# Feed-forward blocks: which down-projections use the seven-product scheme, how many block pairs of the last one run early, where the shared products are folded in, and how many weight splits use an accumulating DMA

A Trainium2 kernel in Tile, reviewed for correctness before it was run.

## The reference

~~~python
import math
import jax, jax.numpy as jnp
from jax import lax
import numpy as np
D_MODEL = 1024
BATCH = 1
SEQ = 256
DEPTH = 2
N_A_LAYERS = DEPTH // 2
N_B_LAYERS = DEPTH - N_A_LAYERS
D_FF = 2816
MOBA_HEADS = 16
MOBA_HEAD_DIM = D_MODEL // MOBA_HEADS
MOBA_BLOCK = 256
MOBA_TOPK = 3
MOBA_Q_CHUNK = 64
REL_BUCKETS = 32
REL_MAX_DIST = 128
MLA_HEADS = 16
MLA_Q_LORA = 384
MLA_KV_LORA = 256
MLA_NOPE = 64
MLA_ROPE = 32
MLA_V = 64
MLA_QK = MLA_NOPE + MLA_ROPE
ATTN_Q_BLOCK = 128
ROPE_BASE = 10000.0
EPS = 1e-6
NEG = -1e30
kernel_name = "yoco_moba_mla_macaron_adaln"
def rms_norm(x, g):
    xf = x.astype(jnp.float32)
    y = xf * lax.rsqrt(jnp.mean(xf * xf, axis=-1, keepdims=True) + EPS)
    return (y * g.astype(jnp.float32)).astype(x.dtype)
def modulate(h, shift, scale):
    return h * (1 + scale[:, None, :]) + shift[:, None, :]
def swiglu(h, w_gate, w_up, w_down):
    return (jax.nn.silu(h @ w_gate) * (h @ w_up)) @ w_down
def t5_bucket(rel):
    n = jnp.maximum(rel, 0)
    max_exact = REL_BUCKETS // 2
    nf = jnp.maximum(n, 1).astype(jnp.float32)
    large = max_exact + (jnp.log(nf / max_exact) / math.log(REL_MAX_DIST / max_exact)
                         * (REL_BUCKETS - max_exact)).astype(jnp.int32)
    large = jnp.minimum(large, REL_BUCKETS - 1)
    return jnp.where(n < max_exact, n, large)
def rope(x, positions):
    half = x.shape[-1] // 2
    inv = ROPE_BASE ** (-jnp.arange(half, dtype=jnp.float32) / half)
    ang = positions.astype(jnp.float32)[..., None] * inv
    cos = jnp.cos(ang)[:, :, None, :]
    sin = jnp.sin(ang)[:, :, None, :]
    x1 = x[..., :half].astype(jnp.float32)
    x2 = x[..., half:].astype(jnp.float32)
    out = jnp.concatenate([x1 * cos - x2 * sin, x2 * cos + x1 * sin], axis=-1)
    return out.astype(x.dtype)
def moba_attention(h, w_qkv, q_g, k_g, w_o, rel_bias, positions):
    B, S, _ = h.shape
    H, Dh, L = MOBA_HEADS, MOBA_HEAD_DIM, MOBA_BLOCK
    qkv = (h @ w_qkv).reshape(B, S, 3, H, Dh)
    q = rms_norm(qkv[:, :, 0], q_g).transpose(0, 2, 1, 3)
    k = rms_norm(qkv[:, :, 1], k_g)
    v = qkv[:, :, 2]
    nb = -(-S // L)
    pad = nb * L - S
    kb = jnp.pad(k, ((0, 0), (0, pad), (0, 0), (0, 0))).reshape(B, nb, L, H, Dh).transpose(0, 3, 1, 2, 4)
    vb = jnp.pad(v, ((0, 0), (0, pad), (0, 0), (0, 0))).reshape(B, nb, L, H, Dh).transpose(0, 3, 1, 2, 4)
    pos_p = jnp.pad(positions, ((0, 0), (0, pad)), mode="edge")
    kmean = jnp.mean(kb.astype(jnp.float32), axis=3)
    gate = jnp.einsum("bhsd,bhnd->bhsn", q.astype(jnp.float32), kmean)
    q_index = jnp.arange(S)
    q_blk = q_index // L
    past = jnp.arange(nb)[None, :] < q_blk[:, None]
    gate = jnp.where(past, gate, -jnp.inf)
    k_sel = min(MOBA_TOPK, nb)
    _, sel = lax.top_k(gate, k_sel)
    own = jnp.broadcast_to(q_blk[None, None, :, None], (B, H, S, 1)).astype(sel.dtype)
    idx = jnp.concatenate([sel, own], axis=-1)
    nslot = k_sel + 1
    slot_valid = jnp.concatenate([jnp.arange(k_sel)[None, :] < q_blk[:, None],
                                  jnp.ones((S, 1), dtype=bool)], axis=-1)
    QC = MOBA_Q_CHUNK
    nc = S // QC
    qs = q.reshape(B, H, nc, QC, Dh).transpose(2, 0, 1, 3, 4)
    idxs = idx.reshape(B, H, nc, QC, nslot).transpose(2, 0, 1, 3, 4)
    qis = q_index.reshape(nc, QC)
    qps = positions.reshape(B, nc, QC).transpose(1, 0, 2)
    svs = slot_valid.reshape(nc, QC, nslot)
    b4 = jnp.arange(B)[:, None, None, None]
    h4 = jnp.arange(H)[None, :, None, None]
    b5 = b4[..., None]
    h5 = h4[..., None]
    bias_t = rel_bias.T
    scale = Dh ** -0.5
    def chunk(args):
        qc, ic, qi, qp, sv = args
        kg = kb[b4, h4, ic]
        vg = vb[b4, h4, ic]
        kidx = ic[..., None] * L + jnp.arange(L)
        kpos = pos_p[b5, kidx]
        bias = bias_t[h5, t5_bucket(qp[:, None, :, None, None] - kpos)]
        s = jnp.einsum("bhqd,bhqnkd->bhqnk", qc, kg).astype(jnp.float32) * scale + bias.astype(jnp.float32)
        mask = (kidx <= qi[None, None, :, None, None]) & sv[None, None, :, :, None]
        s = jnp.where(mask, s, NEG)
        p = jax.nn.softmax(s.reshape(B, H, QC, nslot * L), axis=-1).reshape(s.shape).astype(vg.dtype)
        return jnp.einsum("bhqnk,bhqnkd->bhqd", p, vg)
    o = lax.map(chunk, (qs, idxs, qis, qps, svs))
    o = o.transpose(1, 0, 3, 2, 4).reshape(B, S, H * Dh)
    return o @ w_o
def causal_block_attention(q, k, v, scale):
    B, S, H, D = q.shape
    nq = S // ATTN_Q_BLOCK
    qb = q.reshape(B, nq, ATTN_Q_BLOCK, H, D).transpose(1, 0, 2, 3, 4)
    kpos = jnp.arange(S)
    def one(args):
        qi, start = args
        s = jnp.einsum("bqhd,bkhd->bhqk", qi, k).astype(jnp.float32) * scale
        mask = kpos[None, :] <= (start + jnp.arange(ATTN_Q_BLOCK))[:, None]
        s = jnp.where(mask, s, NEG)
        p = jax.nn.softmax(s, axis=-1).astype(v.dtype)
        return jnp.einsum("bhqk,bkhd->bqhd", p, v)
    o = lax.map(one, (qb, jnp.arange(nq) * ATTN_Q_BLOCK))
    return o.transpose(1, 0, 2, 3, 4).reshape(B, S, H, v.shape[-1])
def mla_shared_kv(x, c_act, kv_ada_w, kv_ada_b, kv_norm_g, w_dkv, kv_a_norm_g, w_uk, w_uv, k_g, positions):
    B, S, _ = x.shape
    shift, scale = jnp.split(c_act @ kv_ada_w + kv_ada_b, 2, axis=-1)
    hs = modulate(rms_norm(x, kv_norm_g), shift, scale)
    ckv_kpe = hs @ w_dkv
    ckv = rms_norm(ckv_kpe[..., :MLA_KV_LORA], kv_a_norm_g)
    kpe = ckv_kpe[..., MLA_KV_LORA:]
    k_nope = (ckv @ w_uk).reshape(B, S, MLA_HEADS, MLA_NOPE)
    v = (ckv @ w_uv).reshape(B, S, MLA_HEADS, MLA_V)
    k = jnp.concatenate([k_nope, jnp.broadcast_to(kpe[:, :, None, :], (B, S, MLA_HEADS, MLA_ROPE))], axis=-1)
    k = rms_norm(k, k_g)
    k = jnp.concatenate([k[..., :MLA_NOPE], rope(k[..., MLA_NOPE:], positions)], axis=-1)
    return k, v
def mla_attention(h, w_dq, q_a_norm_g, w_uq, q_g, w_o, k, v, positions):
    B, S, _ = h.shape
    q = (rms_norm(h @ w_dq, q_a_norm_g) @ w_uq).reshape(B, S, MLA_HEADS, MLA_QK)
    q = rms_norm(q, q_g)
    q = jnp.concatenate([q[..., :MLA_NOPE], rope(q[..., MLA_NOPE:], positions)], axis=-1)
    o = causal_block_attention(q, k, v, MLA_QK ** -0.5)
    return o.reshape(B, S, MLA_HEADS * MLA_V) @ w_o
def setup_inputs(seed: int = 0) -> dict:
    key = jax.random.key(seed)
    ks = iter(jax.random.split(key, 32))
    D, F = D_MODEL, D_FF
    NA, NB = N_A_LAYERS, N_B_LAYERS
    def nrm(shape, fan_in, mult=1.0):
        return jax.random.normal(next(ks), shape, jnp.float32) * (mult * fan_in ** -0.5)
    def gain(shape):
        return 1.0 + 0.02 * jax.random.normal(next(ks), shape, jnp.float32)
    def small(shape, s=0.02):
        return s * jax.random.normal(next(ks), shape, jnp.float32)
    x = jax.random.normal(next(ks), (BATCH, SEQ, D), jnp.float32)
    c = jax.random.normal(next(ks), (BATCH, D), jnp.float32)
    offsets = jax.random.randint(next(ks), (BATCH,), 0, 1024, dtype=jnp.int32)
    positions = offsets[:, None] + jnp.arange(SEQ, dtype=jnp.int32)[None, :]
    return {
        "x": x,
        "c": c,
        "positions": positions,
        "ada_w": nrm((DEPTH, D, 9 * D), D, 0.5),
        "ada_b": small((DEPTH, 9 * D)),
        "norm_g": gain((DEPTH, 3, D)),
        "ffn_w_gate": nrm((DEPTH, 2, D, F), D),
        "ffn_w_up": nrm((DEPTH, 2, D, F), D),
        "ffn_w_down": nrm((DEPTH, 2, F, D), F),
        "rel_bias": small((REL_BUCKETS, MOBA_HEADS), 0.5),
        "moba_w_qkv": nrm((NA, D, 3 * MOBA_HEADS * MOBA_HEAD_DIM), D),
        "moba_q_g": gain((NA, MOBA_HEAD_DIM)),
        "moba_k_g": gain((NA, MOBA_HEAD_DIM)),
        "moba_w_o": nrm((NA, MOBA_HEADS * MOBA_HEAD_DIM, D), MOBA_HEADS * MOBA_HEAD_DIM),
        "kv_ada_w": nrm((D, 2 * D), D, 0.5),
        "kv_ada_b": small((2 * D,)),
        "kv_norm_g": gain((D,)),
        "w_dkv": nrm((D, MLA_KV_LORA + MLA_ROPE), D),
        "kv_a_norm_g": gain((MLA_KV_LORA,)),
        "w_uk": nrm((MLA_KV_LORA, MLA_HEADS * MLA_NOPE), MLA_KV_LORA),
        "w_uv": nrm((MLA_KV_LORA, MLA_HEADS * MLA_V), MLA_KV_LORA),
        "mla_k_g": gain((MLA_QK,)),
        "mla_w_dq": nrm((NB, D, MLA_Q_LORA), D),
        "mla_q_a_norm_g": gain((NB, MLA_Q_LORA)),
        "mla_w_uq": nrm((NB, MLA_Q_LORA, MLA_HEADS * MLA_QK), MLA_Q_LORA),
        "mla_q_g": gain((NB, MLA_QK)),
        "mla_w_o": nrm((NB, MLA_HEADS * MLA_V, D), MLA_HEADS * MLA_V),
    }
def reference(x, c, positions, ada_w, ada_b, norm_g, ffn_w_gate, ffn_w_up, ffn_w_down, rel_bias,
              moba_w_qkv, moba_q_g, moba_k_g, moba_w_o, kv_ada_w, kv_ada_b, kv_norm_g, w_dkv,
              kv_a_norm_g, w_uk, w_uv, mla_k_g, mla_w_dq, mla_q_a_norm_g, mla_w_uq, mla_q_g, mla_w_o):
    c_act = jax.nn.silu(c)
    shared_k = None
    shared_v = None
    for layer in range(DEPTH):
        mods = c_act @ ada_w[layer] + ada_b[layer]
        sh1, sc1, g1, sh2, sc2, g2, sh3, sc3, g3 = jnp.split(mods, 9, axis=-1)
        h = modulate(rms_norm(x, norm_g[layer, 0]), sh1, sc1)
        x = x + 0.5 * g1[:, None, :] * swiglu(h, ffn_w_gate[layer, 0], ffn_w_up[layer, 0], ffn_w_down[layer, 0])
        h = modulate(rms_norm(x, norm_g[layer, 1]), sh2, sc2)
        if layer < N_A_LAYERS:
            mix = moba_attention(h, moba_w_qkv[layer], moba_q_g[layer], moba_k_g[layer],
                                 moba_w_o[layer], rel_bias, positions)
        else:
            if layer == N_A_LAYERS:
                shared_k, shared_v = mla_shared_kv(x, c_act, kv_ada_w, kv_ada_b, kv_norm_g, w_dkv,
                                                   kv_a_norm_g, w_uk, w_uv, mla_k_g, positions)
            j = layer - N_A_LAYERS
            mix = mla_attention(h, mla_w_dq[j], mla_q_a_norm_g[j], mla_w_uq[j], mla_q_g[j],
                                mla_w_o[j], shared_k, shared_v, positions)
        x = x + g2[:, None, :] * mix
        h = modulate(rms_norm(x, norm_g[layer, 2]), sh3, sc3)
        x = x + 0.5 * g3[:, None, :] * swiglu(h, ffn_w_gate[layer, 1], ffn_w_up[layer, 1], ffn_w_down[layer, 1])
    return x
_drawn_inputs = setup_inputs
def setup_inputs(seed=0):
    import zlib
    import numpy as np
    out = dict(_drawn_inputs(seed))
    spreads = {}
    factors = {'ada_b': 2.707,
     'norm_g': 8.0,
     'moba_q_g': 8.0,
     'moba_k_g': 8.0,
     'kv_ada_b': 8.0,
     'kv_norm_g': 8.0,
     'kv_a_norm_g': 22.368,
     'mla_k_g': 23.12,
     'mla_q_a_norm_g': 8.0,
     'mla_q_g': 8.0}
    for name, (base, spread) in spreads.items():
        noise = np.random.default_rng([zlib.crc32(name.encode()), seed]).standard_normal(out[name].shape)
        drawn = base * np.exp(spread * noise) if base else spread * noise
        out[name] = __import__('jax').numpy.asarray(drawn.astype(out[name].dtype))
    for name, factor in factors.items():
        out[name] = (out[name] * factor).astype(out[name].dtype)
    return out
~~~

## The kernel before

This version passed the check below.

Parts that the change does not touch are left out, as marked.

~~~python
import bisect
import heapq
import math
import random
from contextlib import ExitStack, contextmanager
import concourse.bass as bass
import concourse.tile as tile
from concourse import mybir
from concourse.masks import make_identity
from concourse._compat import with_exitstack
F32 = mybir.dt.float32
F32R = mybir.dt.float32r
BF16 = mybir.dt.bfloat16
I32 = mybir.dt.int32
AF = mybir.ActivationFunctionType
ALU = mybir.AluOpType
AX = mybir.AxisListType
PSUM = bass.MemoryType.PSUM
DRAM = bass.MemoryType.DRAM
P = 128
D = 1024
KD = D // P
S = 256
NT = S // P
F = 2816
KF = F // P
FB = 512
TAIL = 4
B1 = 7
STEPS = {(0, 1): "4 p p 4 4 2 4", (1, 0): "4 p p 4 4 2 4", (1, 1): "2 4"}
PAIRED = {(0, 1): 12, (1, 0): 12, (1, 1): 0}
EARLY = {(1, 1): {6: 2, 10: 2, 14: 2, 18: 2}}
SLOTS = 10
DMA_AT = [("gate", f) for f in range(8, 22, 4)]
BEFORE = {key: sum(EARLY.get(key, {}).values()) for key in STEPS}
PAIRS = {key: steps.count("p") + BEFORE[key] for key, steps in STEPS.items()}
BY_DMA = [("ffn_w_" + n, (1, 1), f * P) for n, f in DMA_AT]
FIRST_A = 1024
ADDING = 2.2
WHOLE = 2, 0, 0, 0, 0, 0, 0, 0
WARM = 9
FILL = 6
HALVES = 4
LAST = 3, 3, 3, 4.45
TURN = 5
H = 16
DH = 64
GH = 4
NG = H // GH
QL = 384
KVL = 256
RO = 32
HR = RO // 2
QK = 96
EPS = 1e-6
NEG = -1e30
NB = 32
BUCKET_EDGES = [19, 21, 24, 27, 31, 35, 40, 46, 52, 59, 67, 77, 87, 99, 113]
ROPE_INV = [1.0, 0.5623413324356079, 0.3162277638912201, 0.17782793939113617,
# ... lines 60 to 66 left out
MAGIC = 12582912.0
LOOK = 1
LAG = 11
SIDE_TO = 12, 13
ROPE_AT = 19
HOOKS = (3, 7)
CHAIN = 4.5
T_WAIT = 5.6
TQ_WAIT = 5.4
TK_WAIT = 4.6
S_WAIT = 2.4
PT_WAIT = 5.0
AV_WAIT = 2.6
LAT_WAIT = 5.0
G_WAIT = 2.6
BIAS_WAIT = 3.0
MOBA_PACE = 98.0
FFN_PACE = 172.0
NORMS = [(0, 0), (0, 1), (0, 2), (1, 0), (1, 1), (1, 2), "kv"]
NK = KD * len(NORMS)
# ... lines 87 to 94 left out
def down_tiles(wd, steps, first, pairs, before):
    k, j = 0 if first else 2 * pairs, first + 2 * before
    for step in steps.split():
        n = 2 if step == "p" else int(step)
        for cs in ([(0, 512)] if step == "p" else [(0,), (512,)]):
# ... lines 100 to 103 left out
def weight_tiles():
    for layer in range(2):
        for idx in range(2):
            wg, wu, wd = (("ffn_w_" + n, (layer, idx)) for n in ("gate", "up", "down"))
            if (layer, idx) != (0, 0):
                for w in (wg, wu):
                    for k0 in range(0, KD, 4):
                        yield [(*w, 0)], k0, 4, FB
            pair = PAIRED.get((layer, idx))
            for f0 in range(FB if (layer, idx) != (0, 0) else B1 * P, F, S):
                for w in (wg, wu):
                    yield [(*w, f0)], 0, KD, min(S, F - f0)
                for _ in range(EARLY.get((layer, idx), {}).get(f0 // P + 2, 0)):
                    yield [(*wd, 0), (*wd, 512)], pair, 2, 512
                    pair += 2
# ... lines 119 to 146 left out
def lay_out(v):
    import numpy as np
    def tiled(w, kt):
        return w.reshape(kt, P, -1).transpose(1, 0, 2).reshape(-1)
    out = {"w": np.concatenate([
# ... lines 152 to 176 left out
    for n in ("moba_q_g", "moba_k_g"):
        more.append(np.tile(v[n][0], 2)[:, None])
    for g in (v["mla_q_g"][0], v["mla_k_g"]):
        more += [np.concatenate([g[:DH], np.ones(P - DH, np.float32)])[:, None], np.tile(g[None, DH:], (P, 1))]
# ... lines 181 to 184 left out
    out["tab"] = np.concatenate([*[np.tile(x, (4, 1)) for x in (table[1:], table[:-1], end)], *keys], axis=1)
    for n in ("x", "positions", "kv_a_norm_g", "mla_q_a_norm_g"):
        out[n] = v[n]
    return out
def bcast_row(ap, n, parts=P):
    return bass.AP(tensor=ap.tensor, offset=ap.offset, ap=[[0, parts], [1, n]])
WAKE = 100.0
BEGIN = {"PE": 740.0, "DVE": 820.0, "Activation": 740.0, "Pool": 740.0, "SP": 740.0}
FIRST_BYTE = 2300.0
PER_DMA = 50.0
SWITCH = 240.0
FROM_SHORT = 100.0
COLD = 4050.0
SETTLED = 14e3
FROM_NARROW = 5.2
TABLE = 1280.0
RATE = 330.0
FIRST_RATE = 409.5
FETCH = 19.0e3, 1250.0
FLIGHT = 8
HELD = 40e3
SOON = 600.0
MARGIN = 400.0
ROUND_OF_ORDER = 2
PORT = 250.0
GRIP = 50.0, 725.0, 577.0, 160.0
TRIALS = ((22.03, 5), (28.53, 74), (28.53, 181), (22.87, 220), (27.57, 328), (27.57, 471), (34.83, 1096),
# ... lines 212 to 229 left out
ENGINES = ("PE", "DVE", "Activation", "Pool", "SP")
# ... lines 231 to 278 left out
class Order:
# ... lines 280 to 403 left out
    def needs(self, pe_time):
# ... lines 405 to 415 left out
        return [float(k) if e == "PE" else x for k, (x, e) in enumerate(zip(need, self.eng))]
    def place(self, need, until=1e15):
        n = len(self.ins)
        left, ready, start, done = list(self.npre), [0.0] * n, [1e15] * n, [0.0] * n
# ... lines 420 to 580 left out
        return order, max(done)
    def trial(self, at, seed, best, need):
        rnd, start, pe = random.Random(seed), best[2], best[1]["PE"]
        back, by = 15e3 * rnd.choice((0.3, 1, 2)), 1e3 * rnd.choice((0.3, 1, 3))
# ... lines 585 to 613 left out
    def apply(self):
        info = mybir.DependencyInfo(mybir.DependencyClass.NoSync, mybir.DependencyReason.DATA)
        for ks in self.work_out()[1].values():
            for a, b in zip(ks, ks[1:]):
                self.tc.add_manual_dep(self.ins[b], self.ins[a].name, info, reason="order")
@with_exitstack
def trunk(ctx: ExitStack, tc: tile.TileContext, a: dict, out: bass.AP):
    nc = tc.nc
    cp = ctx.enter_context(tc.tile_pool(name="cp", bufs=1))
    rawp = ctx.enter_context(tc.tile_pool(name="rawp", bufs=3))
    splitp = ctx.enter_context(tc.tile_pool(name="splitp", bufs=8))
    adap = ctx.enter_context(tc.tile_pool(name="adap", bufs=3))
    modp = ctx.enter_context(tc.tile_pool(name="modp", bufs=2))
    hp = ctx.enter_context(tc.tile_pool(name="hp", bufs=1))
    tp = ctx.enter_context(tc.tile_pool(name="tp", bufs=2))
    sp = ctx.enter_context(tc.tile_pool(name="sp", bufs=8))
    dp = ctx.enter_context(tc.tile_pool(name="dp", bufs=1, space=DRAM))
    ps_mm = ctx.enter_context(tc.tile_pool(name="ps_mm", bufs=4, space=PSUM))
    ps_tr = ctx.enter_context(tc.tile_pool(name="ps_tr", bufs=4, space=PSUM))
# ... lines 633 to 637 left out
    pend = []
    busy = [False]
    pace = [None, 0.0]
    def later(us, fn):
# ... lines 642 to 676 left out
    ident = cp.tile([P, P], F32, name="ident")
    make_identity(nc, ident)
    mhalf = cp.tile([P, 8], F32, name="mhalf")
    nc.vector.memset(mhalf, -0.5)
    xs = [cp.tile([P, D], F32, name=f"x{t}") for t in range(NT)]
    pos_f = a["positions"].rearrange("o s -> (o s)")
    all_cols = cp.tile([P, 3 * NK + NT + 4 + 2 * RO], F32, name="cols")
    near_c = cp.tile([P, 4 * KD], F32, name="near")
# ... lines 685 to 687 left out
    for name, n in (("pos", NT), ("moba_q", 1), ("moba_k", 1), ("q", 1), ("q_pe", RO), ("k", 1), ("k_pe", RO)):
        places[name] = all_cols[:, c0:c0 + n]
        c0 += n
    cols = all_cols[:, :3 * NK].rearrange("p (i c) -> p i c", i=3)
    m_cols = cp.tile([P, 2, NK], F32, name="m_cols")
    g_cols = cp.tile([P, 6 * KD], F32, name="g_cols")
    gate_d = [dp.tile([D], F32, name=f"gate_d{i}") for i in range(6)]
    c_b = cp.tile([P, D], F32, name="c_b")
    def split(src, n, by_dma=False):
        hi = splitp.tile([P, n], F32R, tag="hi", name=nm("hi"))
        lo = splitp.tile([P, n], F32R, tag="lo", name=nm("lo"))
        nc.scalar.activation(hi, src, AF.Copy)
        if by_dma:
            nc.scalar.activation(lo, src, AF.Copy, scale=-1.0)
            nc.gpsimd.dma_start(lo.bitcast(F32), src, accum_op=ALU.add)
            return hi, lo
        nc.vector.tensor_tensor(lo, src, hi.bitcast(F32), op=ALU.subtract)
        return hi, lo
    def col_slice(i, key, k0=0, n=KD):
        c0 = NORMS.index(key) * KD + k0
        if i == 2 and key == (0, 0):
            return near[:, 2, k0:k0 + n]
        return (m_cols if i < 2 else cols)[:, i, c0:c0 + n]
    def column(key, i, k, wt):
        c = NORMS.index(key) * KD + k
        b = near[:, i, k:k + 1] if key == (0, 0) else cols[:, i, c:c + 1]
        nc.vector.tensor_tensor_reduce(wt, wt, c_b, 1.0, b, op0=ALU.mult, op1=ALU.add,
                                       accum_out=m_cols[:, i, c:c + 1])
# ... lines 716 to 720 left out
    def mod(*key):
        until(lambda: key in ready)
        return mods.get(key)
    def ada_tile(j, k):
        wt = adap.tile([P, D], F32, tag="adaw", name=nm("adaw"))
        nc.sync.dma_start(wt, a["ada"][j, k])
        return wt
    def ada_cols(j, key, i):
# ... lines 729 to 736 left out
    def ada_gate(j, key, row):
        if not row:
            hold(lambda: nc.sync.dma_start(g_cols, a["gates"]))
        g = g_cols[:, row * KD:(row + 1) * KD]
        for k in range(KD):
# ... lines 742 to 747 left out
        if key[1] != 1:
            nc.vector.tensor_scalar(g, g, 0.5, None, op0=ALU.mult)
        nc.sync.dma_start(gate_d[row].rearrange("(p k) -> p k", k=KD), g)
        t = mods[key, "g"] = modp.tile([P, D], F32, tag="gate", name=nm("gate"))
        nc.sync.dma_start(t, bcast_row(gate_d[row], D))
        ready.add((key, "g"))
        yield
# ... lines 755 to 776 left out
    def seven(raw):
        b = raw.rearrange("p (k h c) -> p k h c", k=2, h=2)
        t13, t24 = [adap.tile([P, 1024], F32, tag="adaw", name=nm(x)) for x in ("t13", "t24")]
        b11 = split(raw[:, :512], 512)
        b2 = split(raw[:, 1024:], 1024)
        nc.vector.tensor_tensor(t13.rearrange("p (k c) -> p k c", k=2), b[:, :, 1, :],
                                raw[:, :1024].rearrange("p (k c) -> p k c", k=2), op=ALU.subtract)
        h13 = split(t13, 1024)
        nc.vector.tensor_tensor(t24[:, :512], t13[:, 512:], raw[:, :512], op=ALU.add)
        nc.vector.tensor_tensor(t24[:, 512:], raw[:, 1024:1536], t24[:, :512], op=ALU.subtract)
        h24 = split(t24, 1024)
        b21, b22 = [[x[:, i * 512:(i + 1) * 512] for x in b2] for i in range(2)]
        t1, t3 = [[x[:, i * 512:(i + 1) * 512] for x in h13] for i in range(2)]
        t2, t4 = [[x[:, i * 512:(i + 1) * 512] for x in h24] for i in range(2)]
        return [b11, b21, b22, t4, t1, t2, t3]
    wsrc = weight_tiles()
    wq, wpos, kept_raw = [], [0], []
    def wload():
        parts, k0, kt, cols = next(wsrc)
        cols *= len(parts)
        whole = parts[0][0] == "w_dkv"
        if whole:
            raw = splitp.tile([P, kt * cols], F32, tag=("hi", "lo")[k0 // 3 % 2], name=nm("whole"))
        else:
            raw = rawp.tile([P, kt * cols], F32, tag="raw", name=nm("raw"))
        n = P * kt * cols
        nc.sync.dma_start(raw, a["w"][wpos[0]:wpos[0] + n].rearrange("(p f) -> p f", p=P))
        wpos[0] += n
        if whole:
            return [raw[:, j * cols:(j + 1) * cols] for j in range(kt)]
        if kt == 2 and len(parts) == 2 and cols == 1024:
            return seven(raw)
        kept_raw[:] = kept_raw[-1:] + [(raw, k0)]
        per = max(1, 1024 // cols)
        pairs = []
        for k0 in range(0, kt, per):
            n = min(per, kt - k0)
            hi, lo = split(raw[:, k0 * cols:(k0 + n) * cols], n * cols, parts[0] in BY_DMA and k0 >= kt // 2)
            for j in range(n):
                pairs.append((hi[:, j * cols:(j + 1) * cols], lo[:, j * cols:(j + 1) * cols]))
        return pairs
    n_tiles = [sum(1 for _ in weight_tiles())]
# ... lines 819 to 825 left out
    def mm3(ps, lh, ll, rh, rl, start, stop):
        nc.tensor.matmul(ps, lh, rh, start=start, stop=False)
        nc.tensor.matmul(ps, lh, rl, start=False, stop=False)
        nc.tensor.matmul(ps, ll, rh, start=False, stop=stop)
        pe(3 * max(256, rh.shape[-1]) * 0.422e-3)
    def mm_tile():
        return ps_mm.tile([P, 512], F32, tag="mm", name=nm("mm"))
    def tr_tile():
        return ps_tr.tile([P, 512], F32, tag="tr", name=nm("tr"))
    def at_tile():
        return ps_tr.tile([P, 512], F32, tag="tr", name=nm("at"))
    def split_evac(hi, lo, ps):
        nc.scalar.activation(hi, ps, AF.Copy)
        return nc.vector.tensor_tensor(lo, ps, hi.bitcast(F32), op=ALU.subtract)
    def small(shape, tag):
        return sp.tile(shape, F32, tag=tag, name=nm(tag))
# ... lines 842 to 854 left out
    def rstd_of(t):
        r = small([P, 1], "rstd")
        nc.gpsimd.tensor_tensor(r, stats[t], mhalf[:, 0:1], op=ALU.pow)
        return r
    due = [0.0]
    def modulate_cols(t, r, keys, c0, n, wait):
        y = tp.tile([P, n], F32, tag="y", name=nm("y"), bufs=4)
        nc.scalar.activation(y, xs[t][:, c0:c0 + n], AF.Copy, scale=r)
        def fin():
# ... lines 864 to 867 left out
            for i, (key, h) in enumerate(keys):
                if h[1] is None:
                    modulate(pt, h[0][:, c0:c0 + n], key, c0 // P, n, on_vector=True)
                    h[2].update(range(c0 // P, (c0 + n) // P))
                    continue
                z = tp.tile([P, n], F32, tag="y", name=nm("z"), bufs=4) if i else y
# ... lines 874 to 879 left out
        later(due[0] - clock[0], fin)
    def modulate(xT, z, key, k0, n, on_vector=False):
        for j in range(n // P):
            shift, scale = [col_slice(i, key, k0 + j, 1) for i in range(2)]
# ... lines 884 to 888 left out
    def split_h(h, c0, n, z):
        ks = slice(c0 // P, (c0 + n) // P)
        h[2].update(range(ks.start, ks.stop))
        return split_evac(h[0][:, ks], h[1][:, ks], z.rearrange("p (k q) -> p k q", q=P))
# ... lines 893 to 899 left out
    def new_h(t):
        if t == 0:
            pair[:] = [hp.tile([P, KD, 2, NT, P], F32R, tag="h", name=nm("h"))]
# ... lines 903 to 915 left out
    def resid(t, half, ps, gate, last=False, part=slice(0, 512), done=512, plus=None):
        cs = slice(half * 512 + part.start, half * 512 + part.stop)
        y = tp.tile([P, 512], F32, tag="ry", name=nm("ry"), bufs=1)[:, part]
# ... lines 919 to 932 left out
    def ffn(layer, idx, h, after, ada_to, start=None):
# ... lines 934 to 936 left out
        with ExitStack() as st:
            gp = st.enter_context(tc.tile_pool(name=nm("gp"), bufs=1))
            gT = {}
            gq = gp
            def units(f, gate, up=None):
                g = gp.tile([P, S], F32, tag="gT", name=nm("g"), bufs=2)
# ... lines 943 to 945 left out
                else:
                    u = gp.tile([P, S], F32, tag="uT", name=nm("u"), bufs=1 if start else 2)
# ... lines 948 to 954 left out
                gh, gl = [pool.tile([P, S], F32R, tag=f"{nme}{slot}", name=nm(nme)) for nme in ("gh", "gl")]
# ... lines 956 to 966 left out
            def left_sums(f, g1, g2):
                j = (f - PAIRED[layer, idx]) // 2
                g1, g2 = [x if isinstance(x, list) else [kslice(x, i) for i in range(NT)] for x in (g1, g2)]
                s = tp.tile([P, 512], F32, tag="ry", name=nm("s"), bufs=1)
# ... lines 971 to 974 left out
                if not early and j == 0:
                    parts = [tp.tile([P, 256], F32R, tag="y", name=nm("sums"), bufs=4) for _ in range(4)]
                    for i in range(2):
                        split_evac(parts[i], parts[i + 2], s[:, i * 256:(i + 1) * 256])
                    sums[j] = [(kslice(parts[i // 2], i % 2), kslice(parts[i // 2 + 2], i % 2)) for i in range(4)]
                    return
                both = gp.tile([P, 1024], F32R, tag="sums", name=nm("sums"), bufs=3) if early else gq.tile(
# ... lines 982 to 984 left out
            if start:
                start(units)
                gq = st.enter_context(tc.tile_pool(name=nm("gp"), bufs=1))
            ada_pace(ada_to, 90.0 if last else FFN_PACE, 40.0 if start else 0.0)
            accs = {t: [] for t in range(NT)}
            parts = [[], []]
            for t in range(0 if start else NT):
                for i, pl in enumerate(parts):
                    ps = mm_tile()
                    for k in range(KD):
# ... lines 995 to 999 left out
                    accs[t].append(ps)
                acc = accs.pop(t)
                g = gp.tile([P, FB], F32, tag="g", name=nm("g"), bufs=1 if pairs else 2)
                nc.scalar.activation(g, acc[0], AF.Silu)
                nc.vector.tensor_tensor(g, acc[1], g, op=ALU.mult)
                def fin(t=t, g=g):
                    pt = tr_tile()
# ... lines 1007 to 1009 left out
                    gh, gl = [gp.tile([P, FB], F32R, tag=f"{nme}_{t}", name=nm(nme)) for nme in ("gh", "gl")]
                    if pairs and not PAIRED[layer, idx]:
                        tall.append(gp.tile([P, FB], F32, name=nm("tall")))
# ... lines 1013 to 1021 left out
            for f0 in range(B1 * P if start else FB, F, S):
                if f0 == side_to and not early:
                    while start and next(side[0], "end") != "end":
                        bias_step()
                    gq = st.enter_context(tc.tile_pool(name=nm("gp"), bufs=1))
                if start and f0 == ROPE_AT * P:
                    hold(rope_tables)
                    hold(mla_consts, 130e3)
                parts = [[], []]
                fs = range(f0 // P, min(f0 + S, F) // P)
                both = (not start or f0 >= side_to) and "acc" not in strassen
                bank = tr_tile if both and (F - f0 + S - 1) // S % 2 else mm_tile
                ps = {f: [bank() for _ in range(2)] for f in fs} if both else {}
                for f, low in [(f, low) for low in range(2) for f in fs] if both else [(f, low) for f in fs for low in range(2)]:
                    if f not in ps:
                        ps[f] = [(tr_tile if early else mm_tile)() for _ in range(2)]
                    for i, pl in enumerate(parts):
                        for k in range(KD):
                            if len(pl) <= k:
# ... lines 1041 to 1043 left out
                            if low:
                                nc.tensor.matmul(ps[f][i][:, S:], w, hs[0], start=False, stop=k == KD - 1)
                                pe(0.12)
                                continue
                            nc.tensor.matmul(ps[f][i], w, hs[2], start=k == 0, stop=False)
                            pe(0.227)
                            if start and k in HOOKS and f0 < side_to:
                                bias_step()
                    if low:
                        g = units(f, *ps[f])
                n = early.get(f0 // P + 2, 0)
                for i in range(n):
                    pair_step(strassen, gT, sums, i == 0, i == n - 1)
            if idx == 0:
                table(AF.Exp, g[:, 0:1])
            if pairs:
                if not early:
                    strassen["pool"] = gq
                seven_down(strassen, gT, sums, after, ada_to)
                return
            for half in range(2):
                acc = [mm_tile() for _ in range(NT)]
                wl = []
                def mms(t, k):
                    until(lambda: (k, t) in gT)
                    mm3(acc[t], *gT[k, t], *wl[k], start=k == 0, stop=k == KF - 1)
                lag = LAG if half == 1 else 0
                for k in range(KF):
# ... lines 1072 to 1074 left out
                    if k - lag >= 0:
                        mms(1, k - lag)
                gate = mod((layer, 2 * idx), "g")
                resid(0, half, acc[0], gate)
                if half == 1:
                    ada_until(ada_to)
                    after(0)
                    for k in range(KF - lag, KF):
                        mms(1, k)
                resid(1, half, acc[1], gate)
            after(1)
    def pair_step(strassen, gT, sums, a, z):
        j = strassen["j"]
        strassen["j"] += 1
        k = PAIRED[strassen["at"]] + 2 * j
        until(lambda: j in sums)
        s1, s2, s3, s4 = sums[j]
        b11, b21, b22, t4, t1, t2, t3 = nextw()
        acc = strassen.setdefault("acc", {})
        if a:
            strassen["shared"] = [tr_tile() for _ in range(4)]
        p1, p5, p6, p7 = strassen["shared"]
        own = [((0, 0), gT[k + 1, 0], b21), ((0, 1), s4, b22), ((1, 0), gT[k + 1, 1], t4)]
        joint = [(p1, gT[k, 0], b11), (p6, s2, t2), (p7, s3, t3), (p5, s1, t1)]
        brief = BEFORE[strassen["at"]] > j
        def add(at, x, w):
            started = at in acc
            if not started:
                acc[at] = mm_tile()
            mm3(acc[at], *x, *w, start=not started, stop=False)
        first = own[:0] if brief and z else own[:2]
        for o in first:
# ... lines 1107 to 1109 left out
        if brief and z:
            kept = strassen.get("kept")
            for i, p in enumerate(strassen["shared"]):
                if kept:
                    nc.vector.tensor_tensor(kept[i], p, kept[i], op=ALU.add)
                else:
                    was = strassen["pool"].tile([P, 512], F32, name=nm("kept"))
                    strassen.setdefault("new", []).append(was)
                    nc.scalar.activation(was, p, AF.Copy)
            strassen["kept"] = kept or strassen["new"]
        for o in own[len(first):]:
            add(*o)
    def seven_down(strassen, gT, sums, after, ada_to):
        halves = lo, hi = slice(0, 512), slice(512, 1024)
        at = strassen["at"]
        acc, pairs = strassen.setdefault("acc", {}), PAIRS[at]
        def rows(ts, half, k0, wl, stop=None):
            for k, w in enumerate(wl, k0):
                for t in ts:
                    until(lambda: (k, t) in gT)
                    started = (t, half) in acc
                    if not started:
                        acc[t, half] = mm_tile()
                    mm3(acc[t, half], *gT[k, t], *w, start=not started, stop=k == stop)
        first = PAIRED[at]
        end = KF if first + 2 * pairs < KF else first
        first_tail = end - TAIL
# ... lines 1137 to 1142 left out
        def step_of(step):
            if step != "p":
# ... lines 1145 to 1147 left out
                return
            j = strassen["j"]
            pair_step(strassen, gT, sums, j == BEFORE[at], j == pairs - 1)
        steps = STEPS[at].split()
        while strassen["j"] < pairs:
            step_of(steps.pop(0))
        gate = mod((at[0], 2 * at[1]), "g")
        def base(t, half, y):
            x = xs[t][:, halves[half]]
            nc.vector.tensor_tensor(y, y, gate[:, halves[half]], op=ALU.mult)
            nc.vector.tensor_tensor(x, x, y, op=ALU.add)
        def plus(y, a, b):
            nc.vector.tensor_tensor(y, a, b, op=ALU.add)
        if BEFORE[at]:
            p1, p5, p6, p7 = strassen["kept"]
            for y, x in ((p6, p1), (p7, p6), (p6, p5), (p5, p7)):
                plus(y, y, x)
        else:
            p1, p5, p6, p7 = strassen["shared"]
            u = adap.tile([P, 1024], F32, tag="adaw", name=nm("u"))
            rest = {(1, i): strassen["pool"].tile([P, 512], F32, name=nm("kept")) for i in range(2)}
            nc.scalar.activation(u[:, lo], p1, AF.Copy)
            plus(u[:, hi], p6, u[:, lo])
            plus(rest[1, 0], p7, u[:, hi])
            plus(u[:, hi], p5, u[:, hi])
            plus(rest[1, 1], p5, rest[1, 0])
        if at == (1, 1):
            base(1, 1, p5)
            rest = {(0, 0): p1, (1, 0): p7, (0, 1): p6}
        else:
            base(0, 0, u[:, lo])
            base(0, 1, u[:, hi])
            while len(steps) > 2:
                step_of(steps.pop(0))
            chunks = []
# ... lines 1183 to 1185 left out
            for t in range(NT):
                for half in range(2):
                    for k, wl in chunks:
                        rows([t], half, k, wl[half], end - 1)
                    resid(t, half, acc[t, half], gate, plus=rest.get((t, half)))
                    if t == 0 and half == 1:
                        ada_until(ada_to)
                if t == 0:
# ... lines 1194 to 1199 left out
        for t in range(NT):
            rows([t], 0, first_tail, wl, end - 1)
            resid(t, 0, acc[t, 0], gate, True, plus=rest[t, 0])
        wl = nextw()
        rows([0], 1, first_tail, wl, end - 1)
        resid(0, 1, acc[0, 1], gate, True, plus=rest[0, 1])
        more = tr_tile()[:, :256]
        scaled = adap.tile([P, TAIL * 256], F32, tag="adaw", name=nm("scaled"))
        cs = slice(768, 1024)
        raw = kept_raw[-1][0]
        nc.vector.tensor_tensor(scaled.rearrange("p (k c) -> p k c", k=TAIL), raw.rearrange("p (k c) -> p k c", k=TAIL)[:, :, 256:],
                                gate[:, None, cs].to_broadcast([P, TAIL, 256]), op=ALU.mult)
        ends = split(scaled, TAIL * 256)
        begun = (1, 1) in acc
        last = acc[1, 1] if begun else mm_tile()
        for j, w in enumerate(wl):
            mm3(last[:, :256], *gT[first_tail + j, 1], *[x[:, :256] for x in w], start=j == 0 and not begun, stop=j == TAIL - 1)
        for j in range(TAIL):
            mm3(more, *gT[first_tail + j, 1], *[x[:, j * 256:(j + 1) * 256] for x in ends], start=j == 0, stop=j == TAIL - 1)
        resid(1, 1, last, gate, True, done=256)
        nc.vector.tensor_tensor(xs[1][:, cs], more, xs[1][:, cs], op=ALU.add)
        nc.scalar.dma_start(out[0, P:, cs], xs[1][:, cs])
        after(1)
    def attention(ap, g, qTs, kTs, vs, bias, oT, state, after_s=None, halves=True):
        pT, ss, sms = {}, [], []
        UNITS = [(0, [0, 1, 2, 3]), (1, [0, 2] if halves else [0, 1]), (1, [1, 3] if halves else [2, 3])]
        def scores():
            until(lambda: "late" in state or state.get("av", 0) >= g // 2 * 2)
            state.pop("late", lambda: None)()
            banks = []
            for t, es in UNITS:
# ... lines 1231 to 1233 left out
                if halves:
                    odd = mm_tile()[:, :2 * P].rearrange("p (e k) -> p e k", k=P) if t == 0 else None
                    banks.append([(odd if odd is not None and e % 2 else ps3)[:, e // 2, :] for e in es])
                    continue
                banks.append([ps3[:, i, :] for i in range(len(es))])
# ... lines 1239 to 1247 left out
            for (t, es), ps3 in zip(UNITS, banks):
                nk = P * (t + 1)
                s3 = ap.tile([P, 512], F32, tag="w", name=nm("s"), bufs=3).rearrange("p (e k) -> p e k", k=nk)
# ... lines 1251 to 1268 left out
        def transposes():
            until(lambda: state.get("av", 0) >= g // 2 * 2)
            for u, (t, es) in enumerate(UNITS):
                pt = at_tile()
# ... lines 1273 to 1275 left out
                w = ap.tile([P, 512], F32, tag="pT", name=nm("pT"), bufs=6)
# ... lines 1277 to 1328 left out
    def head_rstd(ap, src, n, d, extra=None):
        sq = ap.tile([P, 512], F32, tag="sq", name=nm("sq"), bufs=1)[:, :n]
# ... lines 1331 to 1337 left out
    bias_d = dp.tile([3, P // NB, P, H * NB], F32, name="bias_d")
    groups = []
    def bias_steps():
        V = nc.vector
        with ExitStack() as st:
            bp = st.enter_context(tc.tile_pool(name="bp", bufs=1))
            posi = bp.tile([P, S], I32, name="posi")
            nc.sync.dma_start(posi, bcast_row(pos_f, S))
            btab = bp.tile([P, 3 * H + NT * NB], F32, name="btab")
# ... lines 1347 to 1350 left out
            low = bp.tile([P, NB], F32, name="low")
# ... lines 1352 to 1354 left out
            own = bp.tile([P, NB], F32, name="own")
            key = bp.tile([P, NT, NB], F32, name="key")
            least = bp.tile([P, 1], F32, name="least")
            posq = bp.tile([P, S], F32, name="posq")
# ... lines 1359 to 1363 left out
            below = bp.tile([P, NT, NB], F32, name="below")
            V.tensor_scalar(below, key, -1.0, 0.5, op0=ALU.mult, op1=ALU.add)
            yield
            pieces = [[bp.tile([P, 4, H], BF16, name=f"tab{i}{j}") for j in range(3)] for i in range(2)]
            def parts():
                blk = bp.tile([P, 4], F32, name="blk")
                V.tensor_reduce(blk, ident.rearrange("p (j b) -> p j b", b=NB), axis=AX.X, op=ALU.add)
                V.tensor_tensor(tab, prev, tab, op=ALU.subtract)
                for signs in range(2):
                    rows = bp.tile([P, 4, H], F32, tag="rows", name=nm("rows"))
# ... lines 1374 to 1382 left out
            def mms(kb, t, c, oh):
# ... lines 1384 to 1389 left out
                bt = bp.tile([P, H, NB], F32, tag="bt", name=nm("bt"), bufs=3)
# ... lines 1391 to 1395 left out
            for kb in range(NT):
                n = P * (NT - kb)
                for c in range(4):
                    oh = bp.tile([P, 8, n], BF16, tag="oh", name=nm("oh"), bufs=3)
# ... lines 1400 to 1424 left out
    def moba(h, after):
        with ExitStack() as st:
            ap = st.enter_context(tc.tile_pool(name="moba", bufs=1))
            bg = {}
            def load_bias(g):
                bg[g] = ap.tile([P, 3, P // NB, GH * NB], F32, tag="bg", name=nm("bg"))
# ... lines 1431 to 1435 left out
            oTp = ap.tile([P, KD, 2, NT, P], F32R, name="oT")
# ... lines 1437 to 1451 left out
            def qk(g, t, look=None):
                ps = project(g, t, look)
                r = head_rstd(ap, ps, 2 * GH * DH, DH)
                x = qn[g, t] = ap.tile([P, 2 * GH * DH], F32, tag="qn", name=nm("qn"), bufs=2)
# ... lines 1456 to 1459 left out
            def vals(g, t, look=None):
                ps = project(("v", g), t, look)
                if t == 0:
                    v[g] = v[g + 1] = ap.tile([P, NT, 512], F32, tag="v", name=nm("v"), bufs=2)
# ... lines 1464 to 1468 left out
            def to_T(g):
                until(lambda: state.get("s", 0) >= g)
                qT, kT = [ap.tile([P, GH // 2, S], F32, tag=x, name=nm(x)) for x in ("qT", "kT")]
# ... lines 1472 to 1494 left out
    def rope_tables():
        posf = cp.tile([P, NT], F32, name="posf")
        nc.vector.tensor_copy(posf, places["pos"].bitcast(I32))
        inv = cp.tile([P, HR], F32, name="inv")
        for i, vv in enumerate(ROPE_INV):
            nc.gpsimd.memset(inv[:, i:i + 1], vv)
        ang = cp.tile([P, NT, HR], F32, name="ang")
        for t in range(NT):
            nc.vector.tensor_scalar(ang[:, t, :], inv, posf[:, t:t + 1], None, op0=ALU.mult)
        kk = cp.tile([P, NT, HR], F32, name="kk")
# ... lines 1505 to 1510 left out
        for nme, off in (("sin", 0.0), ("cos", math.pi / 2)):
            t_ = cp.tile([P, NT, HR], F32, name="rt_" + nme)
            w_ = cp.tile([P, NT, HR], F32, name="rw_" + nme)
# ... lines 1514 to 1523 left out
    mask = cp.tile([P, NT * P], F32, name="mask")
    def mla_consts():
        def cone(shape, name):
            return cp.tile(shape, F32, name=name)
# ... lines 1528 to 1544 left out
    def rope_apply(ap, dst, src, shape, CG, SG):
        n = math.prod(shape[1:])
        m1, m2 = [ap.tile([P, 256], F32, tag=g, name=nm(g), bufs=1)[:, :n] for g in ("m1", "m2")]
# ... lines 1548 to 1553 left out
    def lat_norm_T(ap, src, n, gain, lat, t):
        y = ap.tile([P, 512], F32, tag="w", name=nm("ly"), bufs=3)[:, :n]
# ... lines 1556 to 1570 left out
    def mla(h, hs, after):
        with ExitStack() as st:
            ap = st.enter_context(tc.tile_pool(name="mla", bufs=2))
            def one(shape, name, dt=F32):
                return ap.tile(shape, dt, name=name, bufs=1)
            ga_kv = ap.tile([P, 2 * QL], F32, tag="qn", name="ga_kv", bufs=1)[:, :KVL]
            nc.scalar.dma_start(ga_kv, bcast_row(a["kv_a_norm_g"], KVL))
            ga_q = ap.tile([P, 2 * QL], F32, tag="kn", name="ga_q", bufs=1)[:, :QL]
# ... lines 1579 to 1582 left out
            NV = KVL + RO
            pls = [[], []]
            for t in range(NT):
                for i, (src, n) in ((1, (h, QL)), (0, (hs, NV))):
# ... lines 1587 to 1602 left out
                    junk = ap.tile([P, 256], F32, tag="m1", name=nm("kj"), bufs=1)[:, :RO]
# ... lines 1604 to 1611 left out
            state = {}
            def proj(t, src, pl_, nk, n):
                until(lambda: t in src[2])
                ps = mm_tile()
# ... lines 1616 to 1622 left out
            def to_T(g, kind, nat, gcol, then):
                dst = ap.tile([QK, GH, S], F32, tag=kind + "T", name=nm(kind + "T"), bufs=1 if kind == "k" else 2)
# ... lines 1625 to 1639 left out
            for g in range(NG):
                then = {}
                pq = nextw()
                qn = ap.tile([P, NT, GH, QK], F32, tag="qn", name=nm("qn"), bufs=1)
# ... lines 1644 to 1653 left out
                kn = ap.tile([P, NT, GH, QK], F32, tag="kn", name=nm("kn"), bufs=1)
                until(lambda: state.get("av", 0) >= g - 2)
                v = vs[g] = ap.tile([P, NT, GH * DH], F32, tag="v", name=nm("v"), bufs=3)
# ... lines 1657 to 1668 left out
    def first(units):
        key = (0, 0)
        n1 = 2 * B1 * P
        with ExitStack() as st:
            fp = st.enter_context(tc.tile_pool(name="fp", bufs=1))
            zeros = fp.tile([P, P], BF16, name="zeros")
            with ranked(-1):
                nc.vector.memset(zeros, 0.0)
            c4 = tp.tile([P, S], F32, tag="y", name=nm("c"), bufs=4)
# ... lines 1678 to 1681 left out
            wt = [[splitp.tile([P, D], F32, tag=g, name=nm("adaw")) for g in ("hi", "lo")] for _ in range(KD)]
            cuts = (0, FIRST_A, n1)
            raws = [rawp.tile([P, 2048], F32, tag="raw", name=nm("raw")) for _ in range(3)]
            raws += [adap.tile([P, D], F32, tag="adaw", name=nm("raw")) for _ in range(3)]
            place = [(r[:, :FIRST_A], r[:, FIRST_A:n1]) for r in raws[:3]]
            place += [(r, fp.tile([P, n1 - FIRST_A], F32, name=nm("raw"))) for r in raws[3:]]
# ... lines 1688 to 1731 left out
            for t in range(NT):
                with ranked(1):
# ... lines 1734 to 1741 left out
                    diag.append(fp.tile([P, P], F32, name=nm("diag")))
# ... lines 1743 to 1747 left out
            def transposed(k):
                xT = ps_x[:, k % 2 * S:(k % 2 + 1) * S]
                with ranked(2 * k + 1):
                    for t in range(NT):
# ... lines 1752 to 1754 left out
                        if k % 2 == 0:
                            y[t] = tp.tile([P, 256], F32, tag="y", name=nm("y"), bufs=4)
# ... lines 1757 to 1762 left out
            for k in range(KD):
                with ranked(2 * k + 2):
# ... lines 1765 to 1778 left out
                    z = tp.tile([P, S], F32, tag="y", name=nm("z"), bufs=4)
                    hh, hl = [h0[0][3][:, k, i].rearrange("p t q -> p (t q)") for i in range(2)]
                    nc.scalar.activation(z, xT[k], AF.Identity, scale=sc, bias=col_slice(0, key, k, 1))
                    hi, lo = [fp.tile([P, n1], F32R, tag=g, name=nm(g), bufs=2) for g in ("whi", "wlo")]
# ... lines 1783 to 1838 left out
    def q_norm(t):
        hkv[t] = adap.tile([P, D], F32, tag="adaw", name=nm("hkv")), None, set()
# ... lines 1841 to 1846 left out
def kernel(**inputs):
# ... lines 1848 to 1852 left out
    for name, v in lay_out(inputs).items():
        v = np.ascontiguousarray(v)
        arrays[f"in_{name}_dram"] = v
        aps[name] = nc.dram_tensor(f"in_{name}_dram", v.shape, mybir.dt.from_np(v.dtype),
                                   kind="ExternalInput").ap()
    out = nc.dram_tensor("out_0_dram", (1, S, D), F32, kind="ExternalOutput").ap()
# ... lines 1859 to 1863 left out
~~~

## The change

The change retunes the feed-forward blocks. Block (0, 1) returns to the plain down-projection, while (1, 1) runs a ninth seven-product pair during its gate/up phase, so only the four-row tail is left at the end. In (1, 0) the combined shared products go into two `adaw` tiles and are added to the residual for all four quadrants at once, which removes the separate `kept` tiles. More low halves of the (1, 1) gate weights are formed by GpSimd accumulating DMAs, to take subtractions off VectorE.

~~~diff
--- before.py
+++ after.py
@@ -26,13 +26,13 @@
 KF = F // P
 FB = 512
 TAIL = 4
 B1 = 7
-STEPS = {(0, 1): "4 p p 4 4 2 4", (1, 0): "4 p p 4 4 2 4", (1, 1): "2 4"}
-PAIRED = {(0, 1): 12, (1, 0): 12, (1, 1): 0}
-EARLY = {(1, 1): {6: 2, 10: 2, 14: 2, 18: 2}}
+STEPS = {(1, 0): "4 p p 4 4 2 4", (1, 1): "4"}
+PAIRED = {(1, 0): 12, (1, 1): 0}
+EARLY = {(1, 1): {6: 2, 10: 2, 14: 2, 18: 2, 20: 1}}
 SLOTS = 10
-DMA_AT = [("gate", f) for f in range(8, 22, 4)]
+DMA_AT = [("gate", f) for f in range(4, 22, 2)]
 BEFORE = {key: sum(EARLY.get(key, {}).values()) for key in STEPS}
 PAIRS = {key: steps.count("p") + BEFORE[key] for key, steps in STEPS.items()}
 BY_DMA = [("ffn_w_" + n, (1, 1), f * P) for n, f in DMA_AT]
 FIRST_A = 1024
@@ -692,15 +692,15 @@
     m_cols = cp.tile([P, 2, NK], F32, name="m_cols")
     g_cols = cp.tile([P, 6 * KD], F32, name="g_cols")
     gate_d = [dp.tile([D], F32, name=f"gate_d{i}") for i in range(6)]
     c_b = cp.tile([P, D], F32, name="c_b")
-    def split(src, n, by_dma=False):
+    def split(src, n, again=None):
         hi = splitp.tile([P, n], F32R, tag="hi", name=nm("hi"))
         lo = splitp.tile([P, n], F32R, tag="lo", name=nm("lo"))
         nc.scalar.activation(hi, src, AF.Copy)
-        if by_dma:
+        if again is not None:
             nc.scalar.activation(lo, src, AF.Copy, scale=-1.0)
-            nc.gpsimd.dma_start(lo.bitcast(F32), src, accum_op=ALU.add)
+            nc.gpsimd.dma_start(lo.bitcast(F32), again, accum_op=ALU.add)
             return hi, lo
         nc.vector.tensor_tensor(lo, src, hi.bitcast(F32), op=ALU.subtract)
         return hi, lo
     def col_slice(i, key, k0=0, n=KD):
@@ -799,9 +799,10 @@
             raw = splitp.tile([P, kt * cols], F32, tag=("hi", "lo")[k0 // 3 % 2], name=nm("whole"))
         else:
             raw = rawp.tile([P, kt * cols], F32, tag="raw", name=nm("raw"))
         n = P * kt * cols
-        nc.sync.dma_start(raw, a["w"][wpos[0]:wpos[0] + n].rearrange("(p f) -> p f", p=P))
+        place = a["w"][wpos[0]:wpos[0] + n].rearrange("(p f) -> p f", p=P)
+        nc.sync.dma_start(raw, place)
         wpos[0] += n
         if whole:
             return [raw[:, j * cols:(j + 1) * cols] for j in range(kt)]
         if kt == 2 and len(parts) == 2 and cols == 1024:
@@ -810,9 +811,10 @@
         per = max(1, 1024 // cols)
         pairs = []
         for k0 in range(0, kt, per):
             n = min(per, kt - k0)
-            hi, lo = split(raw[:, k0 * cols:(k0 + n) * cols], n * cols, parts[0] in BY_DMA and k0 >= kt // 2)
+            at = slice(k0 * cols, (k0 + n) * cols)
+            hi, lo = split(raw[:, at], n * cols, raw[:, at] if parts[0] in BY_DMA and k0 >= kt // 2 else None)
             for j in range(n):
                 pairs.append((hi[:, j * cols:(j + 1) * cols], lo[:, j * cols:(j + 1) * cols]))
         return pairs
     n_tiles = [sum(1 for _ in weight_tiles())]
@@ -1056,10 +1058,8 @@
                     pair_step(strassen, gT, sums, i == 0, i == n - 1)
             if idx == 0:
                 table(AF.Exp, g[:, 0:1])
             if pairs:
-                if not early:
-                    strassen["pool"] = gq
                 seven_down(strassen, gT, sums, after, ada_to)
                 return
             for half in range(2):
                 acc = [mm_tile() for _ in range(NT)]
@@ -1161,23 +1161,25 @@
         if BEFORE[at]:
             p1, p5, p6, p7 = strassen["kept"]
             for y, x in ((p6, p1), (p7, p6), (p6, p5), (p5, p7)):
                 plus(y, y, x)
+            u = v = None
         else:
             p1, p5, p6, p7 = strassen["shared"]
-            u = adap.tile([P, 1024], F32, tag="adaw", name=nm("u"))
-            rest = {(1, i): strassen["pool"].tile([P, 512], F32, name=nm("kept")) for i in range(2)}
+            u, v = [adap.tile([P, 1024], F32, tag="adaw", name=nm("u")) for _ in range(2)]
             nc.scalar.activation(u[:, lo], p1, AF.Copy)
             plus(u[:, hi], p6, u[:, lo])
-            plus(rest[1, 0], p7, u[:, hi])
-            plus(u[:, hi], p5, u[:, hi])
-            plus(rest[1, 1], p5, rest[1, 0])
+            plus(v[:, lo], p7, u[:, hi])
+            plus(v[:, hi], p5, u[:, hi])
         if at == (1, 1):
             base(1, 1, p5)
             rest = {(0, 0): p1, (1, 0): p7, (0, 1): p6}
         else:
             base(0, 0, u[:, lo])
-            base(0, 1, u[:, hi])
+            base(0, 1, v[:, hi])
+            nc.vector.tensor_tensor(u[:, hi], p5, v[:, lo], op=ALU.add)
+            base(1, 0, v[:, lo])
+            base(1, 1, u[:, hi])
             while len(steps) > 2:
                 step_of(steps.pop(0))
             chunks = []
             for step in steps:
@@ -1186,9 +1188,9 @@
             for t in range(NT):
                 for half in range(2):
                     for k, wl in chunks:
                         rows([t], half, k, wl[half], end - 1)
-                    resid(t, half, acc[t, half], gate, plus=rest.get((t, half)))
+                    resid(t, half, acc[t, half], gate)
                     if t == 0 and half == 1:
                         ada_until(ada_to)
                 if t == 0:
                     after(0)
~~~

## The check

The check is the build for the chip, then a run in the instruction-level simulator with its race detector on. The run must end, and the outputs must be finite and agree with the reference within bounds. The ways it can end:

A. it passes
B. a data race: two accesses to the same memory (SBUF, PSUM or DRAM) that nothing orders, a PSUM bank conflict among them
C. a semaphore race: a wait that different increments can meet, or an increment or clear that is not ordered with a wait and can change what the wait sees
D. deadlock or hang: instructions wait on each other for ever, whether the build finds the cycle, the simulator stops, or the run times out
E. NaN or inf turns up in an output or on the way
F. wrong values: finite, but they differ from the reference by more than the check allows
G. a read of memory that was never written or still holds another tile's data, or an access out of bounds
H. the build refuses the kernel: no space, an operand or instruction that the hardware rules do not allow, or a check of the builder such as low-precision accumulation
I. the chip stops the program with an error

## The review, before the run

**Pair counts.** For (1, 1), `BEFORE` is 2+2+2+2+1 = 9 and `PAIRS` is 9, so pairs cover k = 0..17. `first_tail` is 22 - 4 = 18. In `down_tiles` both k and j start at 18, so `"4"` yields exactly rows 18..21. Key 20 fires at `f0 // P == 18`, where gT 16 and 17 already exist. `weight_tiles` tests the same key, so producer and consumer agree.

**The n = 1 group.** Here `a` and `z` are both true. Four fresh `tr` tiles are taken, the products open and close in one step, and the result is added to the existing `kept` tiles. This is safe.

**`sums`, bufs=3.** At f0//P = 16 the live tiles are j = 6, 7, 8. Tile 8 takes the slot of j = 5, which was consumed at key 14. The ten gT slots also suffice: f = 18..21 replace values consumed by key 14.

**The (1, 0) fold.** `u[lo]` = p1 and `u[hi]` = p1+p6. Then `v[lo]` = p1+p6+p7 and `v[hi]` = p1+p6+p5. `u[hi]` is rewritten as p5+`v[lo]` after its last use and before `base(1, 0, v[:, lo])` scales `v[lo]` in place. The four quadrants match the old values. Dropping `plus=` avoids adding them twice.

**`adaw`, bufs=3.** u and v take two slots. `mod(...)` is resolved before them, and no `pe()` call can interleave other tiles before the four `base` calls. No slot cycle appears.

**(0, 1) without pairs.** It uses the loop (0, 0) already used, with `mm3` over all 22 rows. `g` grows to two buffers (2 KiB more), while the 4 KiB `sums` tile and the two 2 KiB `kept` tiles disappear. Space looks fine. Both the layout and the loads come from `weight_tiles`.

**Accumulating DMAs.** `again` is the same slice of `raw`, and Tile orders the ScalarE write, the DMA and the matmul. There are nine such splits instead of four, with the same pattern.

**The final quadrant of (1, 1).** This place deserves the least trust. Formerly `"2"` ran `rows` over both token tiles and both halves, so `acc[1, 1]` held rows 16 and 17 in all 512 columns. The tail then added rows 18..21 only to `last[:, :256]`. Columns 256..511 of the tail went through `more`.

The old result was right only if `resid(1, 1, last, gate, True, done=256)` read all 512 columns, because nothing visible else adds rows 16 and 17 for output columns 768..1023. The default `part=slice(0, 512)` says the same. `done=256` appears to limit only the store, since the other 256 columns leave by `nc.scalar.dma_start(out[0, P:, cs], ...)`.

Now no step precedes the tail. `pair_step` opens only (0, 0), (0, 1) and (1, 0), and `base(1, 1, p5)` puts that quadrant's pair sum straight into `xs`. So `begun` is false and `last` is a new `mm_tile()`. The only writes to it are `mm3(last[:, :256], ...)`.

The `resid` call is unchanged and takes the whole tile, so columns 256..511 are read without ever being written. The `start` flag does not help: the Trainium skill's PSUM page says it clears written bits over the bank and leaves data alone. All four `mm` banks carried full 512-column tiles earlier, so those bytes belong to an earlier tile and the read should be refused. On silicon, stale sums times the gate would enter columns 768..1023 of the second token tile.

The one escape is a test inside the omitted body of `resid` that skips columns past `done`, but that would have lost rows 16 and 17 in the old version.

**Numerics.** Otherwise only rounding changes.

Chances: A 0.15, B 0.01, C 0.01, D 0.04, E 0.05, F 0.06, G 0.63, H 0.04, I 0.01

Forecast: G

## The result

The version read memory that it had not written, or went out of bounds.

~~~text
RuntimeError: Attempt to read data for psum tensor mm_2315_10753 (id: 388) accessed memory that's potentially conflicting with
  - mm_1946_9084 (line 834, id: 326)
~~~

## The repair

A later version passed the same check. Against the failing version:

~~~diff
--- before.py
+++ after.py
@@ -693,19 +693,19 @@
     g_cols = cp.tile([P, 6 * KD], F32, name="g_cols")
     gate_d = [dp.tile([D], F32, name=f"gate_d{i}") for i in range(6)]
     c_b = cp.tile([P, D], F32, name="c_b")
     def split(src, n, again=None):
         hi = splitp.tile([P, n], F32R, tag="hi", name=nm("hi"))
         lo = splitp.tile([P, n], F32R, tag="lo", name=nm("lo"))
         nc.scalar.activation(hi, src, AF.Copy)
         if again is not None:
             nc.scalar.activation(lo, src, AF.Copy, scale=-1.0)
-            nc.gpsimd.dma_start(lo.bitcast(F32), again, accum_op=ALU.add)
+            nc.gpsimd.dma_start(lo, again.bitcast(F32R), accum_op=ALU.add)
             return hi, lo
         nc.vector.tensor_tensor(lo, src, hi.bitcast(F32), op=ALU.subtract)
         return hi, lo
     def col_slice(i, key, k0=0, n=KD):
         c0 = NORMS.index(key) * KD + k0
         if i == 2 and key == (0, 0):
             return near[:, 2, k0:k0 + n]
         return (m_cols if i < 2 else cols)[:, i, c0:c0 + n]
     def column(key, i, k, wt):
@@ -807,19 +807,19 @@
             return [raw[:, j * cols:(j + 1) * cols] for j in range(kt)]
         if kt == 2 and len(parts) == 2 and cols == 1024:
             return seven(raw)
         kept_raw[:] = kept_raw[-1:] + [(raw, k0)]
         per = max(1, 1024 // cols)
         pairs = []
         for k0 in range(0, kt, per):
             n = min(per, kt - k0)
             at = slice(k0 * cols, (k0 + n) * cols)
-            hi, lo = split(raw[:, at], n * cols, raw[:, at] if parts[0] in BY_DMA and k0 >= kt // 2 else None)
+            hi, lo = split(raw[:, at], n * cols, place[:, at] if parts[0] in BY_DMA and k0 >= kt // 2 else None)
             for j in range(n):
                 pairs.append((hi[:, j * cols:(j + 1) * cols], lo[:, j * cols:(j + 1) * cols]))
         return pairs
     n_tiles = [sum(1 for _ in weight_tiles())]
     def ahead(n):
         while len(wq) < n and n_tiles[0]:
             n_tiles[0] -= 1
             wq.append(wload())
     def nextw(look=LOOK):
@@ -1212,19 +1212,22 @@
         nc.vector.tensor_tensor(scaled.rearrange("p (k c) -> p k c", k=TAIL), raw.rearrange("p (k c) -> p k c", k=TAIL)[:, :, 256:],
                                 gate[:, None, cs].to_broadcast([P, TAIL, 256]), op=ALU.mult)
         ends = split(scaled, TAIL * 256)
         begun = (1, 1) in acc
         last = acc[1, 1] if begun else mm_tile()
         for j, w in enumerate(wl):
             mm3(last[:, :256], *gT[first_tail + j, 1], *[x[:, :256] for x in w], start=j == 0 and not begun, stop=j == TAIL - 1)
         for j in range(TAIL):
             mm3(more, *gT[first_tail + j, 1], *[x[:, j * 256:(j + 1) * 256] for x in ends], start=j == 0, stop=j == TAIL - 1)
-        resid(1, 1, last, gate, True, done=256)
+        if begun:
+            resid(1, 1, last, gate, True, done=256)
+        else:
+            resid(1, 1, last[:, :256], gate, True, part=slice(0, 256))
         nc.vector.tensor_tensor(xs[1][:, cs], more, xs[1][:, cs], op=ALU.add)
         nc.scalar.dma_start(out[0, P:, cs], xs[1][:, cs])
         after(1)
     def attention(ap, g, qTs, kTs, vs, bias, oT, state, after_s=None, halves=True):
         pT, ss, sms = {}, [], []
         UNITS = [(0, [0, 1, 2, 3]), (1, [0, 2] if halves else [0, 1]), (1, [1, 3] if halves else [2, 3])]
         def scores():
             until(lambda: "late" in state or state.get("av", 0) >= g // 2 * 2)
             state.pop("late", lambda: None)()
~~~

## Which parts matter

Each of these was run through the same check:

- only the part of the repair at lines 702 to 702 (from `nc.gpsimd.dma_start(lo.bitcast(F32), again, accum_op=ALU.add)`) of the failing version: read memory that it had not written, or went out of bounds, as before
- only the part of the repair at lines 816 to 816 (from `hi, lo = split(raw[:, at], n * cols, raw[:, at] if parts[0] in BY_DMA `) of the failing version: was refused by the build ("DOES NOT COMPILE: [INTERNAL_ERROR] [NCC_INLA001] Unhandled exception with message: === BIR verification failed === / Reason: Instruction output is consumed by FP32r matmult I-9215 but is not rounded to FP32r / Instruction: I-9029")
- only the part of the repair at lines 1221 to 1221 (from `resid(1, 1, last, gate, True, done=256)`) of the failing version: passed the check

## Why

**The fault.** Three lines of `seven_down`'s end for (1, 1) disagree once the schedule changes:

`last = acc[1, 1] if begun else mm_tile()`
`mm3(last[:, :256], ...)`
`resid(1, 1, last, gate, True, done=256)`

The change cut `STEPS` for (1, 1) from `"2 4"` to `"4"` and raised the early pairs from eight to nine.

Before the change, eight pairs covered rows 0 to 15. The `"2"` step then handled rows 16 and 17 for both token tiles and both halves, which opened `acc[1, 1]` over all 512 columns. The tail added rows 18 to 21 to its first 256 columns, and `resid` read all 512. Columns 256 to 511 of that bank then held rows 16 and 17.

After the change, nine pairs cover rows 0 to 17 and nothing runs between the pairs and the tail. `pair_step` opens only (0, 0), (0, 1) and (1, 0), and (1, 1) gets its pair sum through `base(1, 1, p5)`. So `(1, 1) in acc` is false, `begun` is false, and `last` is a fresh bank. The tail writes columns 0 to 255 of it, yet `resid` is still given the whole tile.

Columns 256 to 511 therefore still belong to an earlier tile that used the bank. The tool names the pair: a read of `mm_2315_10753` conflicts with `mm_1946_9084 (line 834, id: 326)`. Both names carry the prefix that `mm_tile` gives.

**Which part of the repair matters.** The new branch at line 1221 alone passed the check. When nothing has begun it calls `resid(1, 1, last[:, :256], gate, True, part=slice(0, 256))`, so only written columns are read.

This is a cure. Columns 768 to 1023 of the second token tile need nothing from `last`: their share of rows 0 to 17 is already in `xs` through `base(1, 1, p5)`, and the tail arrives through `more`. The run that passed also compared values.

**What has nothing to do with it.** The edits at lines 702 and 816 change the accumulating DMA.
- Line 702 alone gave the same class of failure as before.
- Line 816 alone was refused by the build with "Instruction output is consumed by FP32r matmult I-9215 but is not rounded to FP32r".

Line 816 makes the DRAM weights the source instead of the `raw` tile. The full repair, which also has line 702's F32R views, builds, so line 702 serves line 816 and not this fault.

**Not settled.** The bodies of `resid` and of the plain steps in `step_of` are left out, so the reading instruction, its engine and the `rows` calls of the `"2"` step are not shown. The computation that filled `mm_1946_9084` is not identified. The two DMA edits together without the branch were not run. Why the build accepts the plain F32 view when the source is `raw` but refuses it when the source is in DRAM is not explained by the evidence.

## On a chip

Yes, by the documentation: the Trainium skill's PSUM page says a matmul that starts a group clears only the written bits, and bytes it does not write keep old data that VectorE and ScalarE can read. Stale values would then reach the residual in columns 768 to 1023 of the second token tile: wrong values, with no error that the page names for such a read. No run on a chip is shown.

## The review in hindsight

The review named the fault, the place and the letter. The step that decided it was asking what had opened `acc[1, 1]` before: "Now no step precedes the tail", followed by the list of quadrants that `pair_step` opens. That made `begun` false and turned the unchanged `resid` call into a read of 256 unwritten columns.

It also closed the one escape without seeing `resid`: a helper that skipped columns past `done` would have lost rows 16 and 17 in the version that passed. The refused read bears this out, and the repair passes `part=slice(0, 256)` and a narrowed tile in place of `done=256`.

The places it called safe did not fail first, and the version with only the line 1221 branch passed with all of them unchanged: the pair counts, the `sums` slots, the `u`/`v` fold, the two `adaw` slots and the nine accumulating DMAs.

## What to carry to other kernels

When a schedule table loses a step, list the accumulators that step used to open, and follow each "already begun, or take a new tile" branch to its readers. A branch that was always taken one way may feed a reader that is right only for that way. Compare the columns written with the columns read for every partly written PSUM bank: the start flag of a matmul clears bits and not data, so the rest of the bank still holds whatever was there before.
